# PLE projection moved into the gate loop, output projection regrouped, mixing steps reordered, temporary pool resized

A Trainium2 kernel in Tile, reviewed for correctness before it was run.

## The reference

~~~python
import math
import jax, jax.numpy as jnp
from jax import lax
import numpy as np
D_MODEL = 1024
BATCH = 1
SEQ = 512
DEPTH = 2
SB_HEADS = 4
SB_DIM = 64
DIFF_HEADS = 4
DIFF_QK_DIM = 64
DIFF_V_DIM = 2 * DIFF_QK_DIM
MLA_HEADS = 4
MLA_NOPE = 64
MLA_ROPE = 32
MLA_V = 64
MLA_Q_RANK = 256
MLA_KV_RANK = 128
MIX_WIDTH = SB_HEADS * SB_DIM + DIFF_HEADS * DIFF_V_DIM + MLA_HEADS * MLA_V
W_IN_SPLITS = (
    SB_HEADS * SB_DIM,
    SB_HEADS * SB_DIM,
    SB_HEADS * SB_DIM,
    DIFF_HEADS * 2 * DIFF_QK_DIM,
    DIFF_HEADS * 2 * DIFF_QK_DIM,
    DIFF_HEADS * DIFF_V_DIM,
    MLA_Q_RANK,
    MLA_KV_RANK,
    MLA_ROPE,
)
W_IN_COLS = sum(W_IN_SPLITS)
D_FF = 2816
PLE_DIM = 256
ROPE_THETA = 500000.0
PARTIAL_ROT = DIFF_QK_DIM // 4
Q_BLOCK = 128
EPS = 1e-6
kernel_name = 'hybrid_sb_diff_mla_macaron_trunk'
def rms_norm(x, gain):
    xf = x.astype(jnp.float32)
    y = xf * lax.rsqrt(jnp.mean(xf * xf, axis=-1, keepdims=True) + EPS)
    return (y * gain.astype(jnp.float32)).astype(x.dtype)
def rope_tables(positions, rot_dim):
    inv_freq = 1.0 / (ROPE_THETA ** (jnp.arange(0, rot_dim, 2, dtype=jnp.float32) / rot_dim))
    ang = positions.astype(jnp.float32)[..., None] * inv_freq
    return jnp.cos(ang), jnp.sin(ang)
def apply_rope(x, cos, sin):
    half = cos.shape[-1]
    x1 = x[..., :half].astype(jnp.float32)
    x2 = x[..., half:2 * half].astype(jnp.float32)
    rot = jnp.concatenate([x1 * cos - x2 * sin, x2 * cos + x1 * sin], axis=-1).astype(x.dtype)
    return jnp.concatenate([rot, x[..., 2 * half:]], axis=-1)
def swiglu(u, w_gu, w_down):
    g, v = jnp.split(u @ w_gu, 2, axis=-1)
    return (jax.nn.silu(g) * v) @ w_down
def to_blocks(t):
    b, s = t.shape[:2]
    return jnp.swapaxes(t.reshape((b, s // Q_BLOCK, Q_BLOCK) + t.shape[2:]), 0, 1)
def from_blocks(t):
    nb, b, qb = t.shape[:3]
    return jnp.swapaxes(t, 0, 1).reshape((b, nb * qb) + t.shape[3:])
def block_sweep(fn, q):
    nb = q.shape[1] // Q_BLOCK
    starts = jnp.arange(nb, dtype=jnp.int32) * Q_BLOCK
    return from_blocks(lax.map(fn, (to_blocks(q), starts)))
def causal_mask(start, seq, strict):
    qpos = start + jnp.arange(Q_BLOCK, dtype=jnp.int32)
    kpos = jnp.arange(seq, dtype=jnp.int32)
    if strict:
        return kpos[None, :] < qpos[:, None]
    return kpos[None, :] <= qpos[:, None]
def stick_breaking_attention(q, k, v):
    scale = q.shape[-1] ** -0.5
    def blk(args):
        qb, start = args
        z = jnp.einsum('bqhd,bkhd->bhqk', qb, k).astype(jnp.float32) * scale
        mask = causal_mask(start, k.shape[1], True)
        log_beta = jax.nn.log_sigmoid(z)
        log_keep = jnp.where(mask, jax.nn.log_sigmoid(-z), 0.0)
        log_between = lax.cumsum(log_keep, axis=3, reverse=True) - log_keep
        a = jnp.where(mask, jnp.exp(log_beta + log_between), 0.0)
        return jnp.einsum('bhqk,bkhd->bqhd', a.astype(v.dtype), v)
    return block_sweep(blk, q)
def differential_attention(q, k, v, lam):
    scale = q.shape[-1] ** -0.5
    def blk(args):
        qb, start = args
        s = jnp.einsum('bqhcd,bkhcd->bchqk', qb, k).astype(jnp.float32) * scale
        mask = causal_mask(start, k.shape[1], False)
        pr = jax.nn.softmax(jnp.where(mask, s, -jnp.inf), axis=-1)
        attn = pr[:, 0] - lam * pr[:, 1]
        return jnp.einsum('bhqk,bkhe->bqhe', attn.astype(v.dtype), v)
    return block_sweep(blk, q)
def causal_softmax_attention(q, k, v):
    scale = q.shape[-1] ** -0.5
    def blk(args):
        qb, start = args
        s = jnp.einsum('bqhd,bkhd->bhqk', qb, k).astype(jnp.float32) * scale
        mask = causal_mask(start, k.shape[1], False)
        pr = jax.nn.softmax(jnp.where(mask, s, -jnp.inf), axis=-1)
        return jnp.einsum('bhqk,bkhd->bqhd', pr.astype(v.dtype), v)
    return block_sweep(blk, q)
def token_mixing(u, rope_diff, rope_mla, layer, w_in, mla_q_norm, mla_w_uq, mla_kv_norm,
                 mla_w_ukv, lq1, lk1, lq2, lk2, diff_subln, w_out):
    b, s, _ = u.shape
    offsets = list(np.cumsum(W_IN_SPLITS)[:-1])
    (sb_q, sb_k, sb_v, df_q, df_k, df_v, c_q, c_kv, k_pe) = jnp.split(u @ w_in, offsets, axis=-1)
    shp = (b, s, SB_HEADS, SB_DIM)
    out_a = stick_breaking_attention(sb_q.reshape(shp), sb_k.reshape(shp), sb_v.reshape(shp))
    cos_d, sin_d = rope_diff
    qk_shp = (b, s, DIFF_HEADS, 2, DIFF_QK_DIM)
    dq = apply_rope(df_q.reshape(qk_shp), cos_d, sin_d)
    dk = apply_rope(df_k.reshape(qk_shp), cos_d, sin_d)
    dv = df_v.reshape(b, s, DIFF_HEADS, DIFF_V_DIM)
    lambda_init = 0.8 - 0.6 * math.exp(-0.3 * layer)
    f32 = jnp.float32
    lam = (jnp.exp(jnp.sum(lq1.astype(f32) * lk1.astype(f32)))
           - jnp.exp(jnp.sum(lq2.astype(f32) * lk2.astype(f32))) + lambda_init)
    out_b = differential_attention(dq, dk, dv, lam)
    out_b = rms_norm(out_b, diff_subln) * (1.0 - lambda_init)
    cos_m, sin_m = rope_mla
    q_c = (rms_norm(c_q, mla_q_norm) @ mla_w_uq).reshape(b, s, MLA_HEADS, MLA_NOPE + MLA_ROPE)
    q_c = jnp.concatenate([q_c[..., :MLA_NOPE], apply_rope(q_c[..., MLA_NOPE:], cos_m, sin_m)], axis=-1)
    kv = (rms_norm(c_kv, mla_kv_norm) @ mla_w_ukv).reshape(b, s, MLA_HEADS, MLA_NOPE + MLA_V)
    k_rot = apply_rope(k_pe[:, :, None, :], cos_m, sin_m)
    k_c = jnp.concatenate([kv[..., :MLA_NOPE],
                           jnp.broadcast_to(k_rot, (b, s, MLA_HEADS, MLA_ROPE))], axis=-1)
    out_c = causal_softmax_attention(q_c, k_c, kv[..., MLA_NOPE:])
    mixed = jnp.concatenate([out_a.reshape(b, s, -1), out_b.reshape(b, s, -1),
                             out_c.reshape(b, s, -1)], axis=-1)
    return mixed @ w_out
def setup_inputs(seed: int = 0) -> dict:
    key = jax.random.key(seed)
    ks = jax.random.split(key, 32)
    f32 = jnp.float32
    def w(k, shape, fan_in):
        return jax.random.normal(k, shape, f32) * (fan_in ** -0.5)
    def gain(k, shape):
        return 1.0 + 0.02 * jax.random.normal(k, shape, f32)
    L, D = DEPTH, D_MODEL
    return {
        'x': jax.random.normal(ks[0], (BATCH, SEQ, D), f32),
        'p': jax.random.normal(ks[1], (DEPTH, BATCH, SEQ, PLE_DIM), f32),
        'positions': jnp.broadcast_to(jnp.arange(SEQ, dtype=jnp.int32), (BATCH, SEQ)),
        'norm_ffn1': gain(ks[2], (L, D)),
        'w_ffn1_gu': w(ks[3], (L, D, 2 * D_FF), D),
        'w_ffn1_down': w(ks[4], (L, D_FF, D), D_FF),
        'norm_mix': gain(ks[5], (L, D)),
        'w_in': w(ks[6], (L, D, W_IN_COLS), D),
        'mla_q_norm': gain(ks[7], (L, MLA_Q_RANK)),
        'mla_w_uq': w(ks[8], (L, MLA_Q_RANK, MLA_HEADS * (MLA_NOPE + MLA_ROPE)), MLA_Q_RANK),
        'mla_kv_norm': gain(ks[9], (L, MLA_KV_RANK)),
        'mla_w_ukv': w(ks[10], (L, MLA_KV_RANK, MLA_HEADS * (MLA_NOPE + MLA_V)), MLA_KV_RANK),
        'diff_lambda_q1': 0.1 * jax.random.normal(ks[11], (L, DIFF_QK_DIM), f32),
        'diff_lambda_k1': 0.1 * jax.random.normal(ks[12], (L, DIFF_QK_DIM), f32),
        'diff_lambda_q2': 0.1 * jax.random.normal(ks[13], (L, DIFF_QK_DIM), f32),
        'diff_lambda_k2': 0.1 * jax.random.normal(ks[14], (L, DIFF_QK_DIM), f32),
        'diff_subln': gain(ks[15], (L, DIFF_V_DIM)),
        'w_out': w(ks[16], (L, MIX_WIDTH, D), MIX_WIDTH),
        'norm_ffn2': gain(ks[17], (L, D)),
        'w_ffn2_gu': w(ks[18], (L, D, 2 * D_FF), D),
        'w_ffn2_down': w(ks[19], (L, D_FF, D), D_FF),
        'norm_ple': gain(ks[20], (L, D)),
        'w_ple_gate': w(ks[21], (L, D, D), D),
        'w_ple_proj': w(ks[22], (L, PLE_DIM, D), PLE_DIM),
        'norm_final': gain(ks[23], (D,)),
    }
def reference(x, p, positions, norm_ffn1, w_ffn1_gu, w_ffn1_down, norm_mix, w_in, mla_q_norm,
              mla_w_uq, mla_kv_norm, mla_w_ukv, diff_lambda_q1, diff_lambda_k1, diff_lambda_q2,
              diff_lambda_k2, diff_subln, w_out, norm_ffn2, w_ffn2_gu, w_ffn2_down, norm_ple,
              w_ple_gate, w_ple_proj, norm_final):
    cos_d, sin_d = rope_tables(positions, PARTIAL_ROT)
    rope_diff = (cos_d[:, :, None, None, :], sin_d[:, :, None, None, :])
    cos_m, sin_m = rope_tables(positions, MLA_ROPE)
    rope_mla = (cos_m[:, :, None, :], sin_m[:, :, None, :])
    h = x
    for i in range(DEPTH):
        h = h + 0.5 * swiglu(rms_norm(h, norm_ffn1[i]), w_ffn1_gu[i], w_ffn1_down[i])
        h = h + token_mixing(rms_norm(h, norm_mix[i]), rope_diff, rope_mla, i, w_in[i],
                             mla_q_norm[i], mla_w_uq[i], mla_kv_norm[i], mla_w_ukv[i],
                             diff_lambda_q1[i], diff_lambda_k1[i], diff_lambda_q2[i],
                             diff_lambda_k2[i], diff_subln[i], w_out[i])
        h = h + 0.5 * swiglu(rms_norm(h, norm_ffn2[i]), w_ffn2_gu[i], w_ffn2_down[i])
        gate = jax.nn.sigmoid(rms_norm(h, norm_ple[i]) @ w_ple_gate[i])
        h = h + (p[i] @ w_ple_proj[i]) * gate
    return rms_norm(h, norm_final)
_drawn_inputs = setup_inputs
def setup_inputs(seed=0):
    import zlib
    import numpy as np
    out = dict(_drawn_inputs(seed))
    spreads = {}
    factors = {'norm_ffn1': 4.646,
     'mla_q_norm': 8.0,
     'mla_kv_norm': 8.0,
     'diff_subln': 15.041,
     'norm_ffn2': 6.753,
     'norm_ple': 64.0,
     'norm_final': 8.46}
    for name, (base, spread) in spreads.items():
        noise = np.random.default_rng([zlib.crc32(name.encode()), seed]).standard_normal(out[name].shape)
        drawn = base * np.exp(spread * noise) if base else spread * noise
        out[name] = __import__('jax').numpy.asarray(drawn.astype(out[name].dtype))
    for name, factor in factors.items():
        out[name] = (out[name] * factor).astype(out[name].dtype)
    return out
~~~

## The kernel before

This version passed the check below.

Parts that the change does not touch are left out, as marked.

~~~python
import math
import numpy as np
import concourse.bass as bass
import concourse.bacc as bacc
import concourse.tile as tile
from concourse import mybir
from concourse.bass_utils import run_bass_kernel_spmd
F32 = mybir.dt.float32
F32R = mybir.dt.float32r
I32 = mybir.dt.int32
AF = mybir.ActivationFunctionType
ALU = mybir.AluOpType
AX = mybir.AxisListType
PSUM = bass.MemoryType.PSUM
P = 128
S = 512
D = 1024
KD = D // P
FF = 2816
NJ = FF // P
HALVES = ((0, 11), (11, 22))
DEPTH = 2
EPS = 1e-6
HALF_ROWS = (slice(0, S // 2), slice(S // 2, S))
NEG = -1.0e30
INV_D = [float.fromhex(v) for v in (
    '0x1.0000000000000p+0', '0x1.8d27600000000p-3', '0x1.3411900000000p-5', '0x1.ddee9e0000000p-8',
    '0x1.72ba420000000p-10', '0x1.1f91f00000000p-12', '0x1.be21880000000p-15', '0x1.5a0f4e0000000p-17')]
INV_M = [float.fromhex(v) for v in (
    '0x1.0000000000000p+0', '0x1.c2ef780000000p-2', '0x1.8d27600000000p-3', '0x1.5dc95a0000000p-4',
    '0x1.3411900000000p-5', '0x1.0f53860000000p-6', '0x1.ddee9e0000000p-8', '0x1.a4ee400000000p-9',
    '0x1.72ba420000000p-10', '0x1.46831a0000000p-11', '0x1.1f91f00000000p-12', '0x1.fa8b860000000p-14',
    '0x1.be21880000000p-15', '0x1.88ec200000000p-16', '0x1.5a0f4e0000000p-17', '0x1.30c94e0000000p-18')]
ORDER = ('sb', 'df', 'sv', 'lat', 'dv', 'heads', 'o0', 'o2', 'pp', 'o6')
KINDS = ('sb', 'df', 'ml')
def _chunk_plan():
    plan = []
    def ffn(n):
        for lo, hi in HALVES:
            for j in range(lo, hi):
                plan.append((('g', n, j), KD * P))
                plan.append((('v', n, j), KD * P))
            for m in range(KD):
                plan.append((('dn', n, lo, m, 0), 6 * P))
                plan.append((('dn', n, lo, m, 1), 5 * P))
    ffn(1)
    def out(k0, k1):
        step = 8 // (k1 - k0)
        return [(('out', k0, k1, m, m + step), 1024) for m in range(0, KD, step)]
    steps = {
        'sb': [(('in', c * P), KD * P) for c in range(4)],
        'sv': [(('sv', k0, k1), (k1 - k0) * 288) for k0, k1 in ((0, 3), (3, 6), (6, 8))],
        'lat': [(('in', 2304 + c * P), KD * P) for c in range(3)],
        'dv': [(('dv', k0, k0 + 2), 2 * 512) for k0 in range(0, KD, 2)],
        'heads': [(('uq',), 2 * 384), (('ukv',), 512)],
        'df': [(('in', c + m * P), KD * P) for m in range(4) for c in (768, 1280)],
        'o0': out(0, 2), 'o6': out(6, 8), 'o2': out(2, 6),
        'pp': [(('pp', m, m + 4), 2 * 4 * P) for m in range(0, KD, 4)],
    }
    for step in ORDER:
        plan += steps[step]
    ffn(2)
    for m in range(KD):
        plan.append((('pg', m), KD * P))
    return plan
PLAN = _chunk_plan()
WCOLS = sum(c for _, c in PLAN)
def _layer_weights(z, l):
    def kt(w):
        return w.reshape(-1, P, w.shape[1]).transpose(1, 0, 2)
    gu = {1: kt(z['w_ffn1_gu'][l]), 2: kt(z['w_ffn2_gu'][l])}
    dn = {1: kt(z['w_ffn1_down'][l]), 2: kt(z['w_ffn2_down'][l])}
    order = (64 * np.arange(8)[None, :] + np.arange(64)[:, None]).reshape(-1)
    cols = np.arange(z['w_in'].shape[2])
    cols[768:1792] = 768 + np.concatenate([order, 512 + order])
    win, wout = kt(z['w_in'][l][:, cols]), kt(z['w_out'][l])
    pp, pg = kt(z['w_ple_proj'][l]), kt(z['w_ple_gate'][l])
    uq = z['mla_w_uq'][l].reshape(256, 4, 96)
    rot = uq[:, :, 64:].reshape(256, 2, 2, 2, 16).transpose(0, 1, 3, 2, 4)
    uq = kt(np.concatenate([uq[:, :, :64].reshape(256, 256), rot.reshape(256, 128)], axis=1))
    ukv = z['mla_w_ukv'][l].reshape(P, 4, 128)
    ukv = np.concatenate([ukv[:, :, :64].reshape(P, 256), ukv[:, :, 64:].reshape(P, 256)], axis=1)
    sv = np.concatenate([win[:, :, 512:768], win[:, :, 2688:2720]], axis=2)
    parts = []
    for key, cols in PLAN:
        t = key[0]
        if t in 'gv':
            c = key[2] * P + (FF if t == 'v' else 0)
            w = gu[key[1]][:, :, c:c + P]
        elif t == 'dn':
            _, n, lo, m, half = key
            k0, k1 = (lo, lo + 6) if half == 0 else (lo + 6, lo + 11)
            w = dn[n][:, k0:k1, m * P:(m + 1) * P]
        elif t == 'in':
            w = win[:, :, key[1]:key[1] + P]
        elif t == 'sv':
            w = sv[:, key[1]:key[2]]
        elif t == 'dv':
            w = win[:, key[1]:key[2], 1792:2304]
        elif t == 'uq':
            w = uq
        elif t == 'ukv':
            w = ukv
        elif t == 'out':
            _, k0, k1, m0, m1 = key
            w = wout[:, k0:k1, m0 * P:m1 * P]
        elif t == 'pp':
            w = pp[:, :, key[1] * P:key[2] * P]
        else:
            w = pg[:, :, key[1] * P:(key[1] + 1) * P]
        parts.append(np.ascontiguousarray(w).reshape(-1))
        assert parts[-1].size == P * cols, key
    return np.concatenate(parts)
GAINS = (('norm_ffn1', 8), ('norm_mix', 8), ('norm_ffn2', 8), ('norm_ple', 8),
         ('mla_q_norm', 2), ('mla_kv_norm', 1), ('diff_subln', 1))
GCOL = {}
_c = 0
for _l in range(DEPTH):
    for _n, _w in GAINS:
        GCOL[_n, _l] = _c
        _c += _w
GCOL['norm_final', 0] = _c
NG = _c + 8
def _constants():
    c = np.zeros((P, 8), np.float32)
    for r in range(P):
        c[r, 0] = INV_D[r % 64 // 8]
        c[r, 1] = -1.0 if r < 64 else 1.0
        c[r, 4] = INV_M[r % 16]
        c[r, 5] = -1.0 if r % 64 < 32 else 1.0
    k, q = np.arange(S)[None, :], np.arange(P)[:, None]
    m_incl = np.where(k >= q, 0.0, NEG).astype(np.float32)
    m_strict = np.where(k > q, 0.0, NEG).astype(np.float32)[:, :P]
    spread = np.zeros((P, 4, P), np.float32)
    for h in range(4):
        spread[32 * h, h] = 1.0
    return np.concatenate([c, np.eye(P, dtype=np.float32), m_strict, m_incl, spread.reshape(P, 4 * P)], axis=1)
def _layout(z):
    a = {}
    a['xT'] = np.ascontiguousarray(z['x'][0][::-1].T)
    a['pT'] = np.ascontiguousarray(z['p'][:, 0, ::-1].transpose(0, 2, 1))
    a['pos'] = np.ascontiguousarray(z['positions'][0, ::-1]).reshape(1, S)
    a['wts'] = np.stack([_layer_weights(z, l) for l in range(DEPTH)])
    g = [z[n][l].reshape(-1, P).T for l in range(DEPTH) for n, _ in GAINS]
    g.append(z['norm_final'].reshape(-1, P).T)
    a['gains'] = np.ascontiguousarray(np.concatenate(g, axis=1))
    a['lam'] = np.ascontiguousarray(np.stack(
        [z['diff_lambda_' + n] for n in ('q1', 'k1', 'q2', 'k2')], axis=1)).reshape(1, DEPTH * 4 * 64)
    a['cst'] = _constants()
    return a
def _pieces(v, n):
    out = []
    for i in range(n):
        if i == n - 1:
            out.append(float(np.float32(v)))
        else:
            e = math.floor(math.log2(abs(v))) - 11
            p = math.floor(v / 2.0 ** e) * 2.0 ** e
            out.append(p)
            v -= p
    return out
# ... lines 162 to 181 left out
class Meter:
    def __init__(self, eng, clock, name):
        self.eng, self.clock, self.name = eng, clock, name
    def __getattr__(self, method):
        f = getattr(self.eng, method)
        def call(*args, **kw):
            r = f(*args, **kw)
            aps = [(k, v) for k, v in list(enumerate(args)) + list(kw.items()) if hasattr(v, 'tensor')]
            outs = [v for k, v in aps if k in (0, 'out', 'accum_out')]
            ins = [v for k, v in aps if k not in (0, 'out', 'accum_out')]
# ... lines 192 to 194 left out
    def cost(self, method, outs, ins, args):
# ... lines 196 to 202 left out
        if self.name == 'ACT':
            return 0.06 + 0.84e-3 * n + (0.09 if len(ins) > 1 else 0.0)
        fast = method in ('tensor_scalar', 'tensor_copy') and ins[0].space != PSUM
        return 0.07 + (0.53e-3 if fast else 1.04e-3) * n
# ... lines 207 to 213 left out
class Norm:
# ... lines 215 to 221 left out
    def operand(self, k):
        b = self.b
        if k % 4 == 0:
            self.xh, self.xl = b.quad(name='xh'), b.quad(name='xl')
        xh, xl = self.xh[:, k % 4], self.xl[:, k % 4]
        b.split(xh, xl, b.res[k], b.gain(self.name, self.l, k))
        self.x.append((xh, xl))
    def square(self, k, cols=slice(None)):
        b = self.b
        if self.operands or k < KD - 1:
            sq = b.t2(name='sq')[:, cols]
            b.nc.scalar.activation(sq, b.res[k][:, cols], AF.Square)
        if k == 0:
            self.ss = sq
        elif not self.operands and k == KD - 1:
            self.last = b.t2(name='sql') if self.last is None else self.last
            b.nc.scalar.activation(self.last[:, cols], b.res[k][:, cols], AF.Square)
# ... lines 239 to 241 left out
    def rstd(self):
        if self.ss is None:
            for k in range(KD):
                self.square(k)
        return self.b.rsqrt(self.b.colsum([self.ss]), D)
SETS = {AF.Silu: 'silu_and_others', AF.Sin: 'silu_and_others', AF.Sigmoid: 'sigmoid_and_others',
        AF.Exp: 'natural_log_exp_and_others', AF.Ln: 'natural_log_exp_and_others'}
BIAS = 0.5
WINDOW = 4
BANKS = {'bank': 4, 'bank2': 4}
class Body:
    def __init__(self, tc, ctx, a, out, depth=DEPTH):
        self.tc, self.nc, self.a, self.out, self.depth = tc, Engines(tc.nc), a, out, depth
        self.bare = tc.nc
        pool = lambda name, bufs, **kw: ctx.enter_context(tc.tile_pool(name=name, bufs=bufs, **kw))
        self.const = pool('const', 1)
        self.wp = pool('wp', 2)
        self.quads = pool('quads', 10)
        self.temps = pool('temps', 18)
        self.pairs = pool('pairs', 5)
        self.dram = pool('dram', 1, space=bass.MemoryType.DRAM)
        self.stage = pool('stage', 8)
        self.act_set, self.act_load, self.act_users = None, None, []
        self.small = pool('small', 24)
        self.ps = pool('ps', BANKS['bank'], space=PSUM)
        self.ps2 = pool('ps2', BANKS['bank2'], space=PSUM)
        self.any_bank = 0
        self.slots = {kind: [None] * n for kind, n in BANKS.items()}
        self.held = {kind: set() for kind in BANKS}
        self.chunks = [(l, key, cols) for l in range(depth) for key, cols in PLAN]
        self.offs, o = [], 0
        for l in range(depth):
            o = 0
            for _, cols in PLAN:
                self.offs.append(o)
                o += P * cols
        self.fetched, self.loaded, self.next_fetch, self.next_load, self.next_use = {}, {}, 0, 0, 0
    def t2(self, shape=(P, S), dt=F32, name='t2'):
        return self.temps.tile(list(shape), dt, name=name, tag='t2')
    def quad(self, shape=(P, 4, S), dt=F32R, name='q8'):
        return self.quads.tile(list(shape), dt, name=name, tag='q8')
    def sm(self, w=1, name='sm'):
        return self.small.tile([P, w], F32, name=name, tag='sm')
    def act(self, out, in_, func, **kw):
        order = mybir.DependencyInfo(mybir.DependencyClass.NoSync, mybir.DependencyReason.DATA)
        if self.act_set != SETS[func]:
# ... lines 288 to 290 left out
            for u in self.act_users:
                self.tc.add_manual_dep(self.act_load.ins, u.ins.name, order, reason='tables')
            self.act_users = []
        i = self.nc.scalar.activation(out, in_, func, **kw)
        self.tc.add_manual_dep(i.ins, self.act_load.ins.name, order, reason='tables')
        self.act_users = self.act_users[-23:] + [i]
    def slot(self, kind):
        used = self.nc.clock.used
        return min((used.get(n, 0.0), i) for i, n in enumerate(self.slots[kind]) if n not in self.held[kind])
    def bank(self, name='bank', kind='bank', hold=False):
        ps = (self.ps if kind == 'bank' else self.ps2).tile([P, S], F32, name=name, tag=kind)
# ... lines 302 to 306 left out
        return ps
    def bank2(self, name='bank', hold=False):
        return self.bank(name, 'bank2', hold)
    def done(self, ps):
        for held in self.held.values():
            held.discard(ps.tensor.name)
    @staticmethod
    def at_once(steps):
        while True:
            try:
                next(steps)
            except StopIteration as e:
                return e.value
    def room(self, kind):
        while len(self.held[kind]) >= BANKS[kind]:
            yield 'blocked'
        yield from self.after(self.slot(kind)[0] + 0.13)
    def when(self, *aps):
        yield from self.after(max(self.nc.clock.ready(a) for a in aps))
    def after(self, t):
        if self.nc.clock.now['PE'] < t:
            yield t
    def either(self, name='bank'):
        self.any_bank = (self.any_bank + 1) % 8
        return self.bank(name) if (self.any_bank + 1) * BANKS['bank'] // 8 > self.any_bank * BANKS['bank'] // 8 \
            else self.bank2(name)
    def lighter(self, out, in_):
        c = self.nc.clock
        t = {e: c.start(e, [out], [in_]) + m.cost('tensor_copy', [out], [in_], ())
             for e, m in (('ACT', self.nc.scalar), ('DVE', self.nc.vector))}
        t['DVE'] += BIAS
        return min(t, key=t.get)
    def copy(self, out, in_, scale=None):
        nc = self.nc
        if self.lighter(out, in_) == 'ACT':
            if scale is None:
                nc.scalar.copy(out=out, in_=in_)
            else:
                nc.scalar.activation(out, in_, AF.Copy, scale=scale)
# ... lines 346 to 349 left out
    def st2(self, dt=F32, name='st'):
        return self.stage.tile([P, S], dt, name=name, tag='st')
# ... lines 352 to 355 left out
    def fetch(self, i):
        l, key, cols = self.chunks[i]
        raw = self.wp.tile([P, cols], F32, name='raw', tag='raw')
# ... lines 359 to 361 left out
    def split_to(self, i):
        while self.next_load <= i:
# ... lines 364 to 367 left out
            hi = self.wp.tile([P, self.chunks[n][2]], F32R, name='whi', tag='whi')
            lo = self.wp.tile([P, self.chunks[n][2]], F32R, name='wlo', tag='wlo')
            self.split(hi, lo, self.fetched.pop(n))
            self.loaded[n] = (hi, lo)
            self.next_load += 1
    def weights(self, l, key, ahead=2):
        i = self.next_use
        last = len(self.chunks) - 1
# ... lines 376 to 378 left out
        return self.loaded.pop(i)
    def mm3(self, ps, wh, wl, xh, xl, start, stop):
        mm = self.nc.tensor.matmul
        mm(ps, wh, xh, start=start, stop=False)
        mm(ps, wh, xl, start=False, stop=False)
        mm(ps, wl, xh, start=False, stop=stop)
    def split(self, hi, lo, src, scale=None):
# ... lines 386 to 389 left out
        else:
            nc.vector.scalar_tensor_tensor(lo, src, scale, hi.bitcast(F32), op0=ALU.mult, op1=ALU.subtract)
    def colsum(self, tiles, kind='bank'):
        ps = self.bank('sum', kind, hold=True)
        for i, t in enumerate(tiles):
# ... lines 395 to 414 left out
    def setup(self):
        nc, a = self.nc, self.a
        self.gains = self.const.tile([P, NG], F32, name='gains')
# ... lines 418 to 420 left out
        self.res = [self.const.tile([P, S], F32, name=f'res{k}') for k in range(KD)]
# ... lines 422 to 426 left out
        cst = self.cst = self.const.tile([P, 8 + P + P + S + 4 * P], F32, name='cst')
# ... lines 428 to 432 left out
        self.eps = self.const.tile([P, 1], F32, name='eps')
        nc.vector.memset(self.eps, EPS)
        self.ones = self.const.tile([P, P], F32, name='ones')
        nc.vector.memset(self.ones, 1.0)
    def setup_late(self):
# ... lines 438 to 444 left out
        for c in (0, 4):
            s, co = self.sincos(pos, self.cc[:, c:c + 1])
            st = self.const.tile([P, S], F32, name=f'sin{c}')
            nc.vector.tensor_scalar(st, s, self.cc[:, c + 1:c + 2], None, op0=ALU.mult)
            ct = self.const.tile([P, S], F32, name=f'cos{c}')
# ... lines 450 to 452 left out
        lam = self.const.tile([P, self.depth], F32, name='lam')
# ... lines 454 to 462 left out
        self.sub_gain = self.const.tile([P, self.depth], F32, name='sub_gain')
# ... lines 464 to 471 left out
    def sincos(self, pos, inv):
# ... lines 473 to 498 left out
        return s, c
    def ffn(self, l, n, norm, nxt, hook=None):
        nc = self.nc
        x, r = norm.x, None
        for half, (lo, hi) in enumerate(HALVES):
# ... lines 504 to 527 left out
            for m in range(KD):
# ... lines 529 to 537 left out
                if half == 1:
                    nxt.take(m)
    def proj_t(self, l, key, x, box):
        yield from self.room('bank')
        wh, wl = self.weights(l, key)
# ... lines 543 to 669 left out
    def latent_heads(self, l, st):
# ... lines 671 to 684 left out
        for m in (2, 0, 1):
            yield from self.room('bank')
            ps = self.bank('uq')
            for k in range(2):
                c = slice(k * 384 + m * P, k * 384 + (m + 1) * P)
                self.mm3(ps, wq[0][:, c], wq[1][:, c], cn[k][0], cn[k][1], k == 0, k == 1)
            if m == 2:
                self.rotate(ps, self.rope_m, 32, lq[:, m])
            else:
                self.copy(lq[:, m], ps)
            yield 'go'
        for m in range(2):
            yield from self.room('bank')
            ps = self.bank('uk')
            c = slice(m * P, (m + 1) * P)
            self.mm3(ps, wk[0][:, c], wk[1][:, c], cn[2][0], cn[2][1], True, True)
            self.copy(lk[:, m], ps)
            yield 'go'
        st['vm'] = self.quad((P, 4, 256), F32, name='vm')
        for t in range(4):
            yield from self.room('bank')
            ps = self.bank('uv')
            ts = slice(t * P, (t + 1) * P)
            mm = nc.tensor.matmul
            mm(ps[:, 0:256], cn[2][0][:, ts], wk[0][:, 256:512], start=True, stop=False)
            mm(ps[:, 0:256], cn[2][0][:, ts], wk[1][:, 256:512], start=False, stop=False)
            mm(ps[:, 0:256], cn[2][1][:, ts], wk[0][:, 256:512], start=False, stop=True)
            self.copy(st['vm'][:, t], ps[:, 0:256])
            yield 'go'
        st['lat'] = lq, lk
    def latent_ops(self, h, lat):
        lq, lk = lat
        pair, odd = h // 2, h % 2
        rows = slice(64 * odd, 64 * odd + 64)
        a, b = (slice(0, 64), slice(64, P))
        q, k = self.t2(name='qlat'), self.t2(name='klat')
        self.move(q[a], lq[rows, pair])
# ... lines 722 to 725 left out
    def diff_qk(self, l, x, st):
        st['scratch'] = s = self.dram.tile([2, 2, 64, 8, S], F32, name='scratch', tag='scratch')
        for m in range(4):
            for i, c in enumerate((768, 1280)):
                box = []
                yield from self.proj_t(l, ('in', c + m * P), x, box)
# ... lines 732 to 739 left out
    def store(self, s, m, i, parts, st):
        yield from self.when(*parts)
        for p, t in enumerate(parts):
            self.move(s[i, p, 16 * m:16 * m + 16].rearrange('d c t -> (d c) t'), t)
        st['stored'] = st.get('stored', 0) + 1
    def diff_ops(self, st, h):
        s, hc = st['scratch'], slice(2 * h, 2 * h + 2)
        a, b = slice(0, 64), slice(64, P)
        q, kh, kl = (self.pairs.tile([P, 2, S], F32R, name='dops', tag='pr') for _ in range(3))
        self.move(q, s[0, :, :, hc].rearrange('p d c t -> (p d) c t'), self.nc.gpsimd)
        for t, half, p in ((kh, a, 0), (kh, b, 0), (kl, a, 1), (kl, b, 1)):
            self.move(t[half], s[1, p, :, hc], self.nc.gpsimd)
        for c in range(2):
            st['q', 'df', 2 * h + c], st['k', 'df', 2 * h + c] = q[:, c], (kh[:, c], kl[:, c])
    def out_proj(self, l, k0, k1, mixed, nxt=None):
        step = 8 // (k1 - k0)
        for m0 in range(0, KD, step):
            wh, wl = self.weights(l, ('out', k0, k1, m0, m0 + step))
            for m in range(m0, m0 + step):
                yield from self.room('bank')
                ps = self.bank('wo')
                for k in range(k0, k1):
                    yield from self.when(wh, wl, *mixed[k])
                    o = ((k - k0) * step + m - m0) * P
                    c = slice(o, o + P)
                    self.mm3(ps, wh[:, c], wl[:, c], mixed[k][0], mixed[k][1], k == k0, k == k1 - 1)
                    yield 'go'
                self.nc.vector.tensor_tensor(out=self.res[m], in0=ps, in1=self.res[m], op=ALU.add)
                if nxt:
                    nxt.take(m)
    def ple_proj(self, l, st):
        pin = []
        for k in range(2):
            t = self.t2(name='pin')
            self.nc.gpsimd.dma_start(out=t, in_=self.a['pT'][l, k * P:(k + 1) * P, :])
            ph, pl = self.t2(dt=F32R, name='ph'), self.t2(dt=F32R, name='pl')
            self.split(ph, pl, t)
            pin.append((ph, pl))
        st['ple'] = []
        for m0 in range(0, KD, 4):
            wh, wl = self.weights(l, ('pp', m0, m0 + 4))
            for m in range(4):
                yield from self.room('bank')
                yield from self.when(wh, wl, *pin[0], *pin[1])
                ps = self.bank('pp')
                for k in range(2):
                    c = slice((k * 4 + m) * P, (k * 4 + m + 1) * P)
                    self.mm3(ps, wh[:, c], wl[:, c], pin[k][0], pin[k][1], k == 0, k == 1)
                t = self.t2(name='ppj')
                self.copy(t, ps)
                st['ple'].append(t)
                yield 'go'
    def sb_stage(self, st, h, qt):
        nc = self.nc
        n = S - qt * P
        z = yield from self.scores(st, 'sb', h, qt)
        nc.vector.tensor_tensor(out=z[:, 0:P], in0=z[:, 0:P], in1=self.m_strict, op=ALU.add)
        run, beta = self.st2(name='run')[:, 0:n], self.st2(name='beta')[:, 0:n]
        self.act(run, z, AF.Sigmoid, scale=-0.125)
        self.act(beta, z, AF.Sigmoid, scale=0.125)
        self.done(z)
        yield from self.when(run)
        nc.vector.tensor_tensor_scan(run, run, run, 1.0, ALU.mult, ALU.min)
        yield from self.when(beta)
        nc.vector.tensor_tensor(out=beta[:, 1:n], in0=beta[:, 1:n], in1=run[:, 0:n - 1], op=ALU.mult)
        st['weights', 'sb', h, qt] = beta
    def diff_stage(self, st, l, h, qt):
        nc = self.nc
        n = S - qt * P
        z = []
        for c in range(2):
            ps = yield from self.scores(st, 'df', 2 * h + c, qt)
            z.append(self.masked(ps, n, 0.125))
        sm, r = self.sm(2, name='sum'), self.sm(2, name='rec')
        for c, (e, nm) in enumerate(z):
            yield from self.when(e, nm)
            self.act(e, e, AF.Exp, scale=-1.0, bias=nm, accum_out=sm[:, c:c + 1])
        (e0, _), (e1, _) = z
        yield from self.when(sm)
        nc.vector.reciprocal(r, sm)
        nc.vector.tensor_tensor(out=r[:, 1:2], in0=r[:, 1:2], in1=self.lam[:, l:l + 1], op=ALU.mult)
        yield from self.when(r)
        self.copy(e1, e1, r[:, 1:2])
        yield from self.when(e1)
        nc.vector.scalar_tensor_tensor(e0, e0, r[:, 0:1], e1, op0=ALU.mult, op1=ALU.subtract)
        st['weights', 'df', h, qt] = e0
    def mla_stage(self, st, h, qt):
        nc = self.nc
        q0 = qt * P
        n = S - q0
        q, k = st['ops', h]
        yield from self.when(q, k)
        yield from self.room('bank2')
        ps = self.bank2('msc', hold=True)[:, 0:n]
        nc.tensor.matmul(ps, q[:, q0:q0 + P], k[:, q0:], start=True, stop=True)
        e, nm = self.masked(ps, n, 96.0 ** -0.5)
        yield from self.when(e, nm)
        sm, r = self.sm(name='sum'), self.sm(name='rec')
        self.act(e, e, AF.Exp, scale=-1.0, bias=nm, accum_out=sm)
        yield from self.when(sm)
        nc.vector.reciprocal(r, sm)
        yield from self.when(r)
        self.copy(e, e, r)
        st['weights', 'ml', h, qt] = e
    def join_heads(self, st, h, ats, v, tile0):
        while v not in st:
            yield 'blocked'
        yield from self.when(*ats, st[v])
        yield from self.room('bank2')
        ps = self.bank2('av', hold=True)
        for kt in (3, 2, 1, 0):
            n = (kt + 1) * P
            for i, at in enumerate(ats):
                self.nc.tensor.matmul(ps[64 * i:64 * i + 64, 0:n], st[v][:, kt, 64 * (h + i):64 * (h + i) + 64],
                                      at[:, kt, 0:n], start=kt == 3, stop=kt == 0)
# ... lines 855 to 858 left out
    def diff_finish(self, st, h, at):
        while 'dv' not in st:
            yield 'blocked'
        yield from self.when(at, st['dv'])
        yield from self.room('bank2')
        ps = self.bank2('dav')
        self.weighted(ps, at, lambda kt: st['dv'][:, kt, h * P:(h + 1) * P])
        o, sq = self.t2(name='do'), self.t2(name='dsq')
        self.copy(o, ps)
        yield from self.when(o)
        self.nc.scalar.activation(sq, o, AF.Square)
        st['do'].append((o, sq))
    def diff_norm(self, st, l):
        nc = self.nc
        while len(st['do']) < 4:
            yield 'blocked'
        yield from self.when(*(sq for _, sq in st['do']))
# ... lines 876 to 925 left out
    def mixing(self, l, norm, nxt):
# ... lines 927 to 929 left out
        def start():
# ... lines 931 to 940 left out
            for tab in self.rope_d:
                t = self.t2(name='rot')
                nc.vector.tensor_tensor(out=t, in0=tab, in1=r, op=ALU.mult)
                st['rope'].append(t)
            yield from self.room('bank')
            ps = self.bank('rt')
            for t in range(4):
                nc.tensor.transpose(ps[:, t * P:(t + 1) * P], r[:, t * P:(t + 1) * P], self.ident)
            rt = st['rt'] = self.sm(4, name='rt')
            nc.vector.tensor_copy(rt, ps.rearrange('p (t c) -> p t c', t=4)[:, :, 0])
        def sb_v():
            rt = st['rt']
            vs = self.quad((P, 4, 256), F32, name='vs')
            pe = st['pe'] = self.temps.tile([P, 4, P], F32, name='pe', tag='t2')
            nc.gpsimd.memset(pe, 0.0)
            banks = yield from self.proj_n(l, [('sv', 0, 3), ('sv', 3, 6), ('sv', 6, 8)], x, 288)
            for t in range(4):
                self.copy(vs[:, t], banks[t][:, 0:256], rt[:, t:t + 1])
                src = banks[t][:, 256:288].rearrange('p (x i) -> p x i', x=2)
                for odd in range(2):
                    half = pe[:, t, 64 * odd:64 * odd + 64].rearrange('p (x o i) -> p x o i', x=2, o=2)
                    self.copy(half[:, :, odd], src, rt[:, t:t + 1])
                self.done(banks[t])
            st['vs'] = vs
        def diff_v():
            dv = self.quad(dt=F32, name='dv')
            banks = yield from self.proj_n(l, [('dv', k, k + 2) for k in range(0, KD, 2)], x, 512)
            for t in range(4):
                self.copy(dv[:, t], banks[t], st['rt'][:, t:t + 1])
                self.done(banks[t])
            st['dv'] = dv
        stages = [(kind, h, qt) for kind in KINDS for h in range(4) for qt in (3, 2, 1, 0)]
        under_way = []
        def scores():
            for kind, h, qt in stages:
                while len(under_way) >= WINDOW:
                    yield 'blocked'
                if kind == 'sb':
                    stage = self.sb_stage(st, h, qt)
                elif kind == 'df':
                    while st.get('stored') != 8:
                        yield 'blocked'
                    if h == 0 and qt == 3:
                        self.diff_ops(st, 0)
                    elif h < 3 and qt == 1:
                        self.diff_ops(st, h + 1)
                    stage = self.diff_stage(st, l, h, qt)
                else:
                    while 'lat' not in st:
                        yield 'blocked'
                    for i in range(min(h + 2, 4) if qt == 3 else 0):
                        if ('ops', i) not in st:
                            st['ops', i] = self.latent_ops(i, st['lat'])
                    stage = self.mla_stage(st, h, qt)
                under_way.append((kind, h, qt))
                self.spawn(stage, scores)
                yield 'go'
        def values():
            for kind, h, qt in stages:
                while ('weights', kind, h, qt) not in st:
                    yield 'blocked'
                if qt == 3:
                    at = self.quad(dt=F32, name='at')
                yield from self.transposed(at, qt, st.pop(('weights', kind, h, qt)))
                under_way.pop(0)
                yield 'go'
                if qt == 0:
                    if kind == 'df':
                        finish = self.diff_finish(st, h, at)
                    elif h % 2 == 0:
                        even = at
                        continue
                    else:
                        finish = self.join_heads(st, h - 1, (even, at), 'vs' if kind == 'sb' else 'vm',
                                                 0 if kind == 'sb' else 6)
                    self.spawn(finish, values)
                    yield 'go'
        def out(k0, k1):
            while any(k not in st['mixed'] for k in range(k0, k1)):
                yield 'blocked'
            yield from self.out_proj(l, k0, k1, st['mixed'], nxt if ORDER[-1] == f'o{k0}' else None)
        steps = {
            'sb': start, 'sv': sb_v, 'dv': diff_v,
            'lat': lambda: self.latents(l, x, st), 'heads': lambda: self.latent_heads(l, st),
            'df': lambda: self.diff_qk(l, x, st), 'pp': lambda: self.ple_proj(l, st),
            'o0': lambda: out(0, 2), 'o6': lambda: out(6, 8), 'o2': lambda: out(2, 6),
        }
        def fill():
            for step in ORDER:
                yield from steps[step]()
        values, scores = values(), scores()
        st['scores'] = scores
        self.weave([values, self.diff_norm(st, l), scores, fill()])
        return st['ple']
    def ple(self, l, proj, norm, nxt):
        nc = self.nc
        x, r = norm.x, None
        for m in range(KD):
            wh, wl = self.weights(l, ('pg', m))
            ps = self.either('pg')
            for k in range(KD):
                c = slice(k * P, (k + 1) * P)
                self.mm3(ps, wh[:, c], wl[:, c], x[k][0], x[k][1], k == 0, k == KD - 1)
            if r is None:
                r = norm.rstd()
            parts = (slice(0, S),) if m < KD - 1 or nxt.operands else HALF_ROWS
            t = self.t2(name='gate')
            for c in parts:
                nc.vector.tensor_tensor(out=t[:, c], in0=ps[:, c], in1=r[:, c], op=ALU.mult)
                self.act(t[:, c], t[:, c], AF.Sigmoid)
            for c in parts:
                nc.vector.tensor_tensor(out=t[:, c], in0=t[:, c], in1=proj[m][:, c], op=ALU.mult)
                nc.vector.tensor_tensor(out=self.res[m][:, c], in0=t[:, c], in1=self.res[m][:, c], op=ALU.add)
                if len(parts) > 1:
                    nxt.square(m, c)
            if len(parts) == 1:
                nxt.take(m)
    def final(self, norm):
        nc = self.nc
        steps = []
        y, r = self.t2(name='ry'), self.t2(name='rt')
        for c in HALF_ROWS:
            ps = self.bank('sum')[:, c]
            nc.tensor.matmul(ps, self.ones, norm.ss[:, c], start=True, stop=False)
            nc.tensor.matmul(ps, self.ones, norm.last[:, c], start=False, stop=True)
            steps.append(self.rsqrt_steps(ps, D, y[:, c], r[:, c]))
        while steps:
            steps = [s for s in steps if next(s, None) is not None]
        for k in range(KD):
            t = self.t2(name='fin')
            nc.vector.scalar_tensor_tensor(t, self.res[k], self.gain('norm_final', 0, k), r, op0=ALU.mult,
                                           op1=ALU.mult)
            nc.sync.dma_start(out=self.out[k * P:(k + 1) * P, :], in_=t)
    def run(self):
        norm = lambda name, l, **kw: Norm(self, name, l, **kw)
        self.setup()
        n1 = norm('norm_ffn1', 0)
        self.split_to(0)
        for k in range(KD):
            n1.operand(k)
        for l in range(self.depth):
            nm, n2, npl = (norm(n, l) for n in ('norm_mix', 'norm_ffn2', 'norm_ple'))
            self.ffn(l, 1, n1, nm, hook=self.setup_late if l == 0 else None)
            proj = self.mixing(l, nm, n2)
            self.ffn(l, 2, n2, npl)
            n1 = norm('norm_ffn1', l + 1) if l + 1 < self.depth else norm('norm_final', 0, operands=False)
            self.ple(l, proj, npl, n1)
        self.final(n1)
def body(tc, a, out, depth=DEPTH):
    from contextlib import ExitStack
    with ExitStack() as ctx:
        Body(tc, ctx, a, out, depth).run()
def kernel(**inputs):
    z = {k: np.asarray(v) for k, v in inputs.items()}
    arrays = _layout(z)
    nc = bacc.Bacc('TRN2', target_bir_lowering=False, num_devices=1)
    aps = {k: nc.dram_tensor(f'in_{k}', v.shape, mybir.dt.from_np(v.dtype), kind='ExternalInput').ap()
           for k, v in arrays.items()}
    out = nc.dram_tensor('out', (D, S), F32, kind='ExternalOutput').ap()
    with tile.TileContext(nc) as tc:
        body(tc, aps, out)
    r = run_bass_kernel_spmd(nc, [{f'in_{k}': v for k, v in arrays.items()}], core_ids=[0])
    return np.ascontiguousarray(r.results[0]['out'].T[::-1])[None]
~~~

## The change

The PLE projection leaves the mixing phase. Its weights ride in the same chunk as the gate weights, and its product stays in a PSUM bank until the gate multiplies it, so eight SBUF temporaries and their copies disappear. The first six tiles of the output projection become one accumulation group, which saves a pass over the residual. The latent-head projections move ahead of the differential values, so MLA stages can start while that projection fills TensorE. The temporaries pool shrinks to pay for the wider weight chunk.

~~~diff
--- before.py
+++ after.py
@@ -30,9 +30,9 @@
     '0x1.0000000000000p+0', '0x1.c2ef780000000p-2', '0x1.8d27600000000p-3', '0x1.5dc95a0000000p-4',
     '0x1.3411900000000p-5', '0x1.0f53860000000p-6', '0x1.ddee9e0000000p-8', '0x1.a4ee400000000p-9',
     '0x1.72ba420000000p-10', '0x1.46831a0000000p-11', '0x1.1f91f00000000p-12', '0x1.fa8b860000000p-14',
     '0x1.be21880000000p-15', '0x1.88ec200000000p-16', '0x1.5a0f4e0000000p-17', '0x1.30c94e0000000p-18')]
-ORDER = ('sb', 'df', 'sv', 'lat', 'dv', 'heads', 'o0', 'o2', 'pp', 'o6')
+ORDER = ('sb', 'df', 'sv', 'lat', 'heads', 'dv', 'o0', 'o6')
 KINDS = ('sb', 'df', 'ml')
 def _chunk_plan():
     plan = []
     def ffn(n):
@@ -45,24 +45,23 @@
                 plan.append((('dn', n, lo, m, 1), 5 * P))
     ffn(1)
     def out(k0, k1):
         step = 8 // (k1 - k0)
-        return [(('out', k0, k1, m, m + step), 1024) for m in range(0, KD, step)]
+        return [(('out', k0, k1, m, m + step), (k1 - k0) * step * P) for m in range(0, KD, step)]
     steps = {
         'sb': [(('in', c * P), KD * P) for c in range(4)],
         'sv': [(('sv', k0, k1), (k1 - k0) * 288) for k0, k1 in ((0, 3), (3, 6), (6, 8))],
         'lat': [(('in', 2304 + c * P), KD * P) for c in range(3)],
         'dv': [(('dv', k0, k0 + 2), 2 * 512) for k0 in range(0, KD, 2)],
         'heads': [(('uq',), 2 * 384), (('ukv',), 512)],
         'df': [(('in', c + m * P), KD * P) for m in range(4) for c in (768, 1280)],
-        'o0': out(0, 2), 'o6': out(6, 8), 'o2': out(2, 6),
-        'pp': [(('pp', m, m + 4), 2 * 4 * P) for m in range(0, KD, 4)],
+        'o0': out(0, 6), 'o6': out(6, 8),
     }
     for step in ORDER:
         plan += steps[step]
     ffn(2)
     for m in range(KD):
-        plan.append((('pg', m), KD * P))
+        plan.append((('pg', m), (2 + KD) * P))
     return plan
 PLAN = _chunk_plan()
 WCOLS = sum(c for _, c in PLAN)
 def _layer_weights(z, l):
@@ -103,12 +102,11 @@
             w = ukv
         elif t == 'out':
             _, k0, k1, m0, m1 = key
             w = wout[:, k0:k1, m0 * P:m1 * P]
-        elif t == 'pp':
-            w = pp[:, :, key[1] * P:key[2] * P]
         else:
-            w = pg[:, :, key[1] * P:(key[1] + 1) * P]
+            c = slice(key[1] * P, (key[1] + 1) * P)
+            w = np.concatenate([pp[:, :, c], pg[:, :, c]], axis=1)
         parts.append(np.ascontiguousarray(w).reshape(-1))
         assert parts[-1].size == P * cols, key
     return np.concatenate(parts)
 GAINS = (('norm_ffn1', 8), ('norm_mix', 8), ('norm_ffn2', 8), ('norm_ple', 8),
@@ -256,9 +254,9 @@
         pool = lambda name, bufs, **kw: ctx.enter_context(tc.tile_pool(name=name, bufs=bufs, **kw))
         self.const = pool('const', 1)
         self.wp = pool('wp', 2)
         self.quads = pool('quads', 10)
-        self.temps = pool('temps', 18)
+        self.temps = pool('temps', 15)
         self.pairs = pool('pairs', 5)
         self.dram = pool('dram', 1, space=bass.MemoryType.DRAM)
         self.stage = pool('stage', 8)
         self.act_set, self.act_load, self.act_users = None, None, []
@@ -766,30 +764,17 @@
                     yield 'go'
                 self.nc.vector.tensor_tensor(out=self.res[m], in0=ps, in1=self.res[m], op=ALU.add)
                 if nxt:
                     nxt.take(m)
-    def ple_proj(self, l, st):
+    def ple_input(self, l):
         pin = []
         for k in range(2):
             t = self.t2(name='pin')
             self.nc.gpsimd.dma_start(out=t, in_=self.a['pT'][l, k * P:(k + 1) * P, :])
             ph, pl = self.t2(dt=F32R, name='ph'), self.t2(dt=F32R, name='pl')
             self.split(ph, pl, t)
             pin.append((ph, pl))
-        st['ple'] = []
-        for m0 in range(0, KD, 4):
-            wh, wl = self.weights(l, ('pp', m0, m0 + 4))
-            for m in range(4):
-                yield from self.room('bank')
-                yield from self.when(wh, wl, *pin[0], *pin[1])
-                ps = self.bank('pp')
-                for k in range(2):
-                    c = slice((k * 4 + m) * P, (k * 4 + m + 1) * P)
-                    self.mm3(ps, wh[:, c], wl[:, c], pin[k][0], pin[k][1], k == 0, k == 1)
-                t = self.t2(name='ppj')
-                self.copy(t, ps)
-                st['ple'].append(t)
-                yield 'go'
+        return pin
     def sb_stage(self, st, h, qt):
         nc = self.nc
         n = S - qt * P
         z = yield from self.scores(st, 'sb', h, qt)
@@ -1021,36 +1006,36 @@
             yield from self.out_proj(l, k0, k1, st['mixed'], nxt if ORDER[-1] == f'o{k0}' else None)
         steps = {
             'sb': start, 'sv': sb_v, 'dv': diff_v,
             'lat': lambda: self.latents(l, x, st), 'heads': lambda: self.latent_heads(l, st),
-            'df': lambda: self.diff_qk(l, x, st), 'pp': lambda: self.ple_proj(l, st),
-            'o0': lambda: out(0, 2), 'o6': lambda: out(6, 8), 'o2': lambda: out(2, 6),
+            'df': lambda: self.diff_qk(l, x, st),
+            'o0': lambda: out(0, 6), 'o6': lambda: out(6, 8),
         }
         def fill():
             for step in ORDER:
                 yield from steps[step]()
         values, scores = values(), scores()
         st['scores'] = scores
         self.weave([values, self.diff_norm(st, l), scores, fill()])
-        return st['ple']
-    def ple(self, l, proj, norm, nxt):
+    def ple(self, l, pin, norm, nxt):
         nc = self.nc
         x, r = norm.x, None
         for m in range(KD):
             wh, wl = self.weights(l, ('pg', m))
-            ps = self.either('pg')
-            for k in range(KD):
-                c = slice(k * P, (k + 1) * P)
-                self.mm3(ps, wh[:, c], wl[:, c], x[k][0], x[k][1], k == 0, k == KD - 1)
+            proj, ps = self.bank2('pp'), self.bank('pg')
+            for bank, xs, w0 in ((proj, pin, 0), (ps, x, 2)):
+                for k, (xh, xl) in enumerate(xs):
+                    c = slice((w0 + k) * P, (w0 + k + 1) * P)
+                    self.mm3(bank, wh[:, c], wl[:, c], xh, xl, k == 0, k == len(xs) - 1)
             if r is None:
                 r = norm.rstd()
             parts = (slice(0, S),) if m < KD - 1 or nxt.operands else HALF_ROWS
             t = self.t2(name='gate')
             for c in parts:
                 nc.vector.tensor_tensor(out=t[:, c], in0=ps[:, c], in1=r[:, c], op=ALU.mult)
                 self.act(t[:, c], t[:, c], AF.Sigmoid)
             for c in parts:
-                nc.vector.tensor_tensor(out=t[:, c], in0=t[:, c], in1=proj[m][:, c], op=ALU.mult)
+                nc.vector.tensor_tensor(out=t[:, c], in0=t[:, c], in1=proj[:, c], op=ALU.mult)
                 nc.vector.tensor_tensor(out=self.res[m][:, c], in0=t[:, c], in1=self.res[m][:, c], op=ALU.add)
                 if len(parts) > 1:
                     nxt.square(m, c)
             if len(parts) == 1:
@@ -1080,12 +1065,13 @@
             n1.operand(k)
         for l in range(self.depth):
             nm, n2, npl = (norm(n, l) for n in ('norm_mix', 'norm_ffn2', 'norm_ple'))
             self.ffn(l, 1, n1, nm, hook=self.setup_late if l == 0 else None)
-            proj = self.mixing(l, nm, n2)
-            self.ffn(l, 2, n2, npl)
+            self.mixing(l, nm, n2)
+            pin = []
+            self.ffn(l, 2, n2, npl, hook=lambda: pin.extend(self.ple_input(l)))
             n1 = norm('norm_ffn1', l + 1) if l + 1 < self.depth else norm('norm_final', 0, operands=False)
-            self.ple(l, proj, npl, n1)
+            self.ple(l, pin, npl, n1)
         self.final(n1)
 def body(tc, a, out, depth=DEPTH):
     from contextlib import ExitStack
     with ExitStack() as ctx:
~~~

## The check

The check is the build for the chip, then a run in the instruction-level simulator with its race detector on. The run must end, and the outputs must be finite and agree with the reference within bounds. The ways it can end:

A. it passes
B. a data race: two accesses to the same memory (SBUF, PSUM or DRAM) that nothing orders, a PSUM bank conflict among them
C. a semaphore race: a wait that different increments can meet, or an increment or clear that is not ordered with a wait and can change what the wait sees
D. deadlock or hang: instructions wait on each other for ever, whether the build finds the cycle, the simulator stops, or the run times out
E. NaN or inf turns up in an output or on the way
F. wrong values: finite, but they differ from the reference by more than the check allows
G. a read of memory that was never written or still holds another tile's data, or an access out of bounds
H. the build refuses the kernel: no space, an operand or instruction that the hardware rules do not allow, or a check of the builder such as low-precision accumulation
I. the chip stops the program with an error

## The review, before the run

**Layouts, safe.** `out(0, 6)` gives `step = 8 // 6 = 1` and eight chunks of 6·1·128 = 768 columns. The offset `((k - k0) * step + m - m0) * P` becomes `k * P`, which matches `wout[:, 0:6, ...]`. `out(6, 8)` stays at 1024 columns. A `pg` chunk is 2 + 8 blocks, 1280 columns, and `w0` of 0 and 2 picks the right blocks. Plan and consumer both follow `ORDER`.

**SBUF size, safe.** The three `wp` tags with two buffers grow by 256·4·6 = 6144 bytes per partition. `temps` falls by 3·2048 = 6144 bytes.

**PSUM in `ple`, safe.** `proj` is in `bank2` and `ps` in `bank`, one each per trip, and each has its own start and stop. The multiply by `proj[:, c]` has one PSUM input, since `t` is in SBUF. Tile orders the matmuls against the DVE reads.

**`pin`, safe.** The lambda runs inside the same loop iteration, so `l` and `pin` bind correctly. Four F32R temporaries stay live through `ffn` and `ple`, where eight `ppj` tiles lived before.

**Numerics, safe.** Only the grouping of the output sums changes.

**Temporaries, tight.** `out(0, 6)` now waits for mixed tiles 0 to 5. If their high and low parts are `t2` tiles, which the omitted lines would settle, 12 of 15 slots are held. `qlat` and `klat` for two heads make 16. MLA scoring can still release those, so this looks tight rather than closed.

**Quads, the least trusted place.** `self.quads` has 10 slots under one tag.
- `operand` allocates `xh` and `xl` at k = 0 and k = 4, so x takes 4 slots. `diff_v` reads x through `proj_n`, so x stays live until the `dv` matmuls finish.
- Each differential head's `at = self.quad(dt=F32, name='at')` is held until `diff_finish`, which waits on `while 'dv' not in st`.
- `latent_heads` writes `lq`, `lk` and `vm`. The first two appear to be quads, although their allocation is omitted.

In the old order `dv` came first. Its matmuls released x before `lq`, `lk` and `vm` were needed. The peak was then dv 1 + four `at` + three latent quads = 8, plus MLA `at` tiles.

In the new order x is still held during `heads`. If all four differential heads have begun transposing, the count is x 4 + `at` 4 + `lq` 1 + `lk` 1 = 10. `vm` is the eleventh tile.

It then looks as if nothing can give a slot back. The four `uv` matmul groups fill the four `bank` slots, and their copies wait for `vm`. The `dv` accumulators use the same tag and come later, so they cannot start. Without them x is not released and `diff_finish` cannot read `dv`. The values of `lq` and `lk` are needed by all four heads' `latent_ops`, which are reached only after `lat` is set. This would be a cycle over slots, which the build finds.

With only three differential `at` tiles ahead of `vm`, the total is exactly 10. The fourth `at` then waits for the `dv` matmuls, which can run, and there is no deadlock.

So the outcome turns on code order. `scores` and `values` are not gated by quads; `WINDOW` and `room` count stages and PSUM banks only. Between the last `df` store and `vm` lie `sv` (96 matmuls of 288 columns), the stick-breaking joins, `lat` (72 of 512) and the `uq` and `uk` groups. That is roughly 40 to 55 µs of TensorE time.

A differential stage costs about 3.3 µs shared between ACT and DVE, so roughly 2 µs each when balanced. Twelve stages, after which the fourth `at` begins, take about 25 to 35 µs including the DMA round trip. The fourth `at` most likely precedes `vm`.

**Races, semaphores, uninitialised reads.** Tile generates all ordering, and no manual dependency was changed.

Chances: A 0.36, B 0.01, C 0.01, D 0.54, E 0.01, F 0.02, G 0.01, H 0.03, I 0.01.

Forecast: D

## The result

The version deadlocked.

~~~text
DeadlockException: Deadlock detected!
Tile whi_4704 (needed by I-4706, InstTensorCopy from kernel.py::186) is waiting for a slot of tag 'whi' (without tag= or offset=, a tile's tag is its name) of pool 'wp' (bufs=2); all of that tag's slots are held by whi_4389, whi_4552.
Tile raw_4728 (needed by I-4729, InstDMACopy from kernel.py::358) is waiting for a slot of tag 'raw' (without tag= or offset=, a tile's tag is its name) of pool 'wp' (bufs=2); all of that tag's slots are held by raw_4550, raw_4702.
Tile ml_4694 (needed by I-4696, InstTensorScalarPtr from kernel.py::186) is waiting for a slot of tag 't2' of pool 'temps' (bufs=15); all of that tag's slots are held by do_4646, do_4654, mh_3563, mh_3576, mh_4479, mh_4611, mh_4679, mh_4684, mh_4693, ml_3564, ml_3577, ml_4480, ml_4612, ml_4680, ml_4685.
If the tiles on a line above must be live at the same time, raise bufs= for their tag or give some of them another tag.
  line 1086, in kernel: with tile.TileContext(nc) as tc:
~~~

## The repair

A later version passed the same check. Against the failing version:

~~~diff
--- before.py
+++ after.py
@@ -25,42 +25,42 @@
 NEG = -1.0e30
 INV_D = [float.fromhex(v) for v in (
     '0x1.0000000000000p+0', '0x1.8d27600000000p-3', '0x1.3411900000000p-5', '0x1.ddee9e0000000p-8',
     '0x1.72ba420000000p-10', '0x1.1f91f00000000p-12', '0x1.be21880000000p-15', '0x1.5a0f4e0000000p-17')]
 INV_M = [float.fromhex(v) for v in (
     '0x1.0000000000000p+0', '0x1.c2ef780000000p-2', '0x1.8d27600000000p-3', '0x1.5dc95a0000000p-4',
     '0x1.3411900000000p-5', '0x1.0f53860000000p-6', '0x1.ddee9e0000000p-8', '0x1.a4ee400000000p-9',
     '0x1.72ba420000000p-10', '0x1.46831a0000000p-11', '0x1.1f91f00000000p-12', '0x1.fa8b860000000p-14',
     '0x1.be21880000000p-15', '0x1.88ec200000000p-16', '0x1.5a0f4e0000000p-17', '0x1.30c94e0000000p-18')]
-ORDER = ('sb', 'df', 'sv', 'lat', 'heads', 'dv', 'o0', 'o6')
+ORDER = ('sb', 'df', 'sv', 'lat', 'dv', 'heads', 'o0', 'o2', 'o6')
 KINDS = ('sb', 'df', 'ml')
 def _chunk_plan():
     plan = []
     def ffn(n):
         for lo, hi in HALVES:
             for j in range(lo, hi):
                 plan.append((('g', n, j), KD * P))
                 plan.append((('v', n, j), KD * P))
             for m in range(KD):
                 plan.append((('dn', n, lo, m, 0), 6 * P))
                 plan.append((('dn', n, lo, m, 1), 5 * P))
     ffn(1)
     def out(k0, k1):
         step = 8 // (k1 - k0)
-        return [(('out', k0, k1, m, m + step), (k1 - k0) * step * P) for m in range(0, KD, step)]
+        return [(('out', k0, k1, m, m + step), 1024) for m in range(0, KD, step)]
     steps = {
         'sb': [(('in', c * P), KD * P) for c in range(4)],
         'sv': [(('sv', k0, k1), (k1 - k0) * 288) for k0, k1 in ((0, 3), (3, 6), (6, 8))],
         'lat': [(('in', 2304 + c * P), KD * P) for c in range(3)],
         'dv': [(('dv', k0, k0 + 2), 2 * 512) for k0 in range(0, KD, 2)],
         'heads': [(('uq',), 2 * 384), (('ukv',), 512)],
         'df': [(('in', c + m * P), KD * P) for m in range(4) for c in (768, 1280)],
-        'o0': out(0, 6), 'o6': out(6, 8),
+        'o0': out(0, 2), 'o6': out(6, 8), 'o2': out(2, 6),
     }
     for step in ORDER:
         plan += steps[step]
     ffn(2)
     for m in range(KD):
         plan.append((('pg', m), (2 + KD) * P))
     return plan
 PLAN = _chunk_plan()
 WCOLS = sum(c for _, c in PLAN)
@@ -1002,19 +1002,19 @@
                     yield 'go'
         def out(k0, k1):
             while any(k not in st['mixed'] for k in range(k0, k1)):
                 yield 'blocked'
             yield from self.out_proj(l, k0, k1, st['mixed'], nxt if ORDER[-1] == f'o{k0}' else None)
         steps = {
             'sb': start, 'sv': sb_v, 'dv': diff_v,
             'lat': lambda: self.latents(l, x, st), 'heads': lambda: self.latent_heads(l, st),
             'df': lambda: self.diff_qk(l, x, st),
-            'o0': lambda: out(0, 6), 'o6': lambda: out(6, 8),
+            'o0': lambda: out(0, 2), 'o6': lambda: out(6, 8), 'o2': lambda: out(2, 6),
         }
         def fill():
             for step in ORDER:
                 yield from steps[step]()
         values, scores = values(), scores()
         st['scores'] = scores
         self.weave([values, self.diff_norm(st, l), scores, fill()])
     def ple(self, l, pin, norm, nxt):
         nc = self.nc
~~~

## Which parts matter

Each of these was run through the same check:

- only the part of the repair at lines 49 to 49 (from `return [(('out', k0, k1, m, m + step), (k1 - k0) * step * P) for m in `) of the failing version: was refused by the build ("AssertionError: ('out', 0, 6, 0, 1) /   line 1081, in kernel: arrays = _layout(z) /   line 141, in _layout: a['wts'] = np.stack([_layer_weights(z, l) for l in range(DEPTH)])")
- only the part of the repair at lines 57 to 57 (from `'o0': out(0, 6), 'o6': out(6, 8),`) of the failing version: was refused by the build ("AssertionError: ((0, ('out', 0, 2, 0, 4), 1024), 0, ('out', 0, 6, 0, 1)) /   line 1015, in fill: yield from steps[step]() /   line 1006, in out: yield from self.out_proj(l, k0, k1, st['mixed'], nxt if ORDER[-1] == f'o{k0}' else None)")
- only the part of the repair at lines 1011 to 1011 (from `'o0': lambda: out(0, 6), 'o6': lambda: out(6, 8),`) of the failing version: was refused by the build ("AssertionError: ((0, ('out', 0, 6, 0, 1), 768), 0, ('out', 0, 2, 0, 4)) /   line 1015, in fill: yield from steps[step]() /   line 1006, in out: yield from self.out_proj(l, k0, k1, st['mixed'], nxt if ORDER[-1] == f'o{k0}' else None)")
- the repair without its part at lines 34 to 34 (from `ORDER = ('sb', 'df', 'sv', 'lat', 'heads', 'dv', 'o0', 'o6')`) of the failing version: gave wrong values ("output 0 (1, 512, 1024): relative error 1.062e+00 (under 2e-2 is asked for); farthest at (0, 433, 474): -16.76059913635254 for 29.35077667236328")
- the repair without its part at lines 49 to 49 (from `return [(('out', k0, k1, m, m + step), (k1 - k0) * step * P) for m in `) of the failing version: passed the check
- the repair without its part at lines 1011 to 1011 (from `'o0': lambda: out(0, 6), 'o6': lambda: out(6, 8),`) of the failing version: was refused by the build ("AssertionError: ((0, ('out', 0, 2, 0, 4), 1024), 0, ('out', 0, 6, 0, 1)) /   line 1015, in fill: yield from steps[step]() /   line 1006, in out: yield from self.out_proj(l, k0, k1, st['mixed'], nxt if ORDER[-1] == f'o{k0}' else None)")

## Why

**The tool's lines.** Fifteen `t2` slots are held by two `do` tiles, seven `mh` and six `ml`. The waiter is `ml_4694`. The lines that write the `mh` and `ml` tiles are left out. `mixed[k][0]` and `mixed[k][1]` are the high and low parts of a mixed tile, so reading `mh`/`ml` as that pair is an inference, and the counts fit it.

**Code order.** The numbers rise as the code is traced.

- Four pairs precede `do_4646` and `do_4654`: 3563, 3576, 4479 and 4611.
- `diff_norm` waits on `while len(st['do']) < 4`, so none of these four can be differential. They match the four calls of `join_heads`: two `sb` (tiles 0, 1) and two `ml` (tiles 6, 7).
- The pairs 4679, 4684 and 4693 follow. They fit differential heads 0, 1 and 2, with the `do` tiles of heads 2 and 3 still needed.
- `ml_4694` comes after all fifteen holders. The `out` matmuls come later still, because `out(0, 6)` yields `'blocked'` until tiles 0 to 5 are all in `st['mixed']`.

**Arithmetic.** At the block there are sb 4 + MLA 4 + heads 0 and 1 4 + `mh_4693` 1 + `do` 2 = 15. `ml_4694` would be the sixteenth. Head 3 would then need 4 + 4 + 8 + 1 = 17.

**The cycle.** `ml_4694` waits for a slot.

- The sb pairs and the finished differential pairs are released only by `out(0, 6)`, whose groups also accumulate tiles 4 and 5, neither of which is complete yet.
- The MLA pairs wait for `out(6, 8)`, which is later in `ORDER`.
- The `do` tiles wait for their own splits.

The `whi` and `raw` lines follow from this. `whi_4389` and `whi_4552` are probably the first two `out` chunks, waiting for the same matmuls. `whi_4704` queues behind them, and `raw_4728` behind that.

Three edits meet here:

- `'o0': out(0, 6)` keeps the sb pairs until every differential tile exists.
- `'heads'` before `'dv'` lets MLA joins finish before `diff_finish`, which waits for `dv`.
- `pool('temps', 15)` is below the counted 17. The former 18 would cover that count (not run).

**The repair.** `out(0, 2)` needs only tiles 0 and 1, so four slots return without any differential tile. The count falls to 8 + 4 + 1 = 13, with the pool still at 15. On this count the wait no longer closes on itself; the repair that passed also puts `'dv'` back before `'heads'`.

- The two `out(0, 2)` / `out(2, 6)` entries, in the plan and in `steps`, must change together. Either alone is refused by an assertion, as is the repair without the `steps` part.
- The `ORDER` line must name `'o2'`. Without that part the run gave wrong values, because tiles 2 to 5 were never projected.
- The column count at line 49 is irrelevant. `(k1 - k0) * step * P` is 1024 for all three calls, and the repair passed without it.

**Not settled.** No run separates moving `'dv'` back before `'heads'` from adding `'o2'`. By the count, `'heads'` first with the split projection also fits (not run). Whether `out(0, 6)` would pass with the old step order, or with a larger pool, is not run either.

## On a chip

The build refuses the kernel, so no program reaches the chip. The same cycle written by hand with semaphores would be an unsatisfiable set of waits, which the Trainium skill's page "Debugging Trainium Hangs" lists as a cause of kernel hangs.

## The review in hindsight

The letter was right and the cycle was not. The review put its weight on `quads`: "`vm` is the eleventh tile." The tool names no quad at all. The repair run without its `ORDER` part kept `'heads'` before `'dv'` with ten quads and got as far as an output comparison, so the quad cycle did not arise there. The timing estimate behind it ("The fourth `at` most likely precedes `vm`") decided the forecast and was not needed.

The real pool was looked at and set aside: "12 of 15 slots are held. `qlat` and `klat` for two heads make 16. MLA scoring can still release those". That counted the operands of MLA scoring but not its result. `join_heads` for `'ml'` is passed 6 as its first tile, so it makes tiles 6 and 7, four more `t2` tiles on the same assumption. With `'vm'` made before `dv` they can exist before `diff_finish` runs, and `out(6, 8)` stands after `out(0, 6)`. Twelve plus four is sixteen against `pool('temps', 15)`, and none of the sixteen goes back before `out(0, 6)` runs. Visible lines gave that count once mixed tiles were assumed to be `t2`, an assumption the review rightly marked as resting on omitted lines.

## What to carry to other kernels

When accumulation groups are merged, list what the merged group now waits for and what it alone releases. Inputs that an earlier, smaller group used to free can now stay live until the last input exists. When producers are also reordered, add every result that can now finish before that group and is consumed after it, and compare the sum with `bufs`. Count the outputs of a stage as well as its operands, especially when the same change shrinks the pool.
